# A change to a kernel

A Trainium2 kernel in raw Bass. Each change is traced through the code before it is run; then its result is given, and at the end why.

## The inputs

From the reference program:

~~~python
D_MODEL = 2048
BATCH = 1
SEQ = 256
DEPTH = 2
HEAD_DIM = 128
A_WIDTH = D_MODEL // 2
A_GROUPS = A_WIDTH // 128
CHUNK = 128
B_HEADS = (D_MODEL // 2) // HEAD_DIM
B_WIDTH = B_HEADS * HEAD_DIM
DILATED_PAIRS = ((128, 1), (512, 4), (2048, 16))
ATT_BLOCK = 128
C_HEADS = D_MODEL // HEAD_DIM
C_WIDTH = C_HEADS * HEAD_DIM
D_FF = 4 * D_MODEL
N_EVEN = (DEPTH + 1) // 2
N_ODD = DEPTH // 2
RMS_EPS = 1e-6
LN_EPS = 1e-5
kernel_name = "hybrid_gmlp_dilated_stickbreak_trunk"
_drawn_inputs = setup_inputs
def setup_inputs(seed: int = 0) -> dict:
    key = jax.random.key(seed)
    ks = jax.random.split(key, 16)
    f32 = jnp.float32
    def nrm(k, shape, scale):
        return jax.random.normal(k, shape, f32) * scale
    def gain(k, shape):
        return 1.0 + 0.02 * jax.random.normal(k, shape, f32)
    return {
        "x": jax.random.normal(ks[0], (BATCH, SEQ, D_MODEL), f32),
        "norm_pre_mix": gain(ks[1], (DEPTH, D_MODEL)),
        "norm_post_mix": gain(ks[2], (DEPTH, D_MODEL)),
        "norm_pre_ffn": gain(ks[3], (DEPTH, D_MODEL)),
        "norm_post_ffn": gain(ks[4], (DEPTH, D_MODEL)),
        "ab_w_in": nrm(ks[5], (N_EVEN, D_MODEL, 2 * A_WIDTH + 3 * B_WIDTH), D_MODEL ** -0.5),
        "sgu_ln_g": gain(ks[6], (N_EVEN, A_WIDTH)),
        "sgu_ln_b": nrm(ks[7], (N_EVEN, A_WIDTH), 0.02),
        "sgu_w": nrm(ks[8], (N_EVEN, A_GROUPS, CHUNK, CHUNK), CHUNK ** -0.5),
        "sgu_b": 1.0 + nrm(ks[9], (N_EVEN, A_GROUPS, CHUNK), 0.1),
        "ab_w_out": nrm(ks[10], (N_EVEN, A_WIDTH + B_WIDTH, D_MODEL), (A_WIDTH + B_WIDTH) ** -0.5),
        "sb_w_in": nrm(ks[11], (N_ODD, D_MODEL, 3 * C_WIDTH), D_MODEL ** -0.5),
        "sb_w_out": nrm(ks[12], (N_ODD, C_WIDTH, D_MODEL), C_WIDTH ** -0.5),
        "ffn_w1": nrm(ks[13], (DEPTH, D_MODEL, D_FF), D_MODEL ** -0.5),
        "ffn_w2": nrm(ks[14], (DEPTH, D_FF, D_MODEL), D_FF ** -0.5),
    }
def setup_inputs(seed=0):
    import zlib
    import numpy as np
    out = dict(_drawn_inputs(seed))
    spreads = {}
    factors = {'norm_post_mix': 2.941,
     'norm_pre_ffn': 3.245,
     'norm_post_ffn': 10.363,
     'sgu_ln_g': 6.931,
     'sgu_ln_b': 7.124}
    for name, (base, spread) in spreads.items():
        noise = np.random.default_rng([zlib.crc32(name.encode()), seed]).standard_normal(out[name].shape)
        drawn = base * np.exp(spread * noise) if base else spread * noise
        out[name] = __import__('jax').numpy.asarray(drawn.astype(out[name].dtype))
    for name, factor in factors.items():
        out[name] = (out[name] * factor).astype(out[name].dtype)
    return out
~~~

## The kernel

This version passes the check below. Parts that the changes do not touch are left out, as marked.

~~~python
from contextlib import ExitStack
import numpy as np
import concourse.bass as bass
from concourse import mybir
F32 = mybir.dt.float32
F32R = mybir.dt.float32r
ALU = mybir.AluOpType
ACT = mybir.ActivationFunctionType
AX = mybir.AxisListType
P = 128
T = 256
TB = T // P
D = 2048
KT = D // P
NC = 512
TICKS = KT // 2
QUARTERS = 4
RING = 4
# ... lines 19 to 21 left out
DFF = 4 * D
FGROUPS = DFF // D
HG = 4
L0_HEADS = 8
L1_GROUPS = 4
SCALE = float(P) ** -0.5
RMS_EPS = 1e-6
LN_EPS = 1e-5
TRI = 3 * P
FAR = 1e30
ROW_HALVES = [(b, slice(h * D // 2, (h + 1) * D // 2)) for b in range(TB) for h in range(2)]
U_IN0, U_OUT0, U_FFN0, U_IN1, U_OUT1, U_FFN1, UNITS = 0, 10, 14, 46, 58, 62, 94
OUT_ORDER = ([(u, s) for u in range(3) for s in range(6)] + [(u, s) for u in range(3) for s in (6, 7)]
             + [(3, s) for s in range(8)])
OUT_BUF = [0, 1, 2, 0]
OUT_POST = {20: 0, 22: 1, 24: 2}
# ... lines 38 to 49 left out
def trunk_kernel(nc, x_in, pre_mix, post_mix, pre_ffn, post_ffn, ab_w_in, ln_g, ln_b, sgu_w, sgu_b,
                 ab_w_out, sb_w_in, sb_w_out, ffn_w1, ffn_w2, shapes, out):
    ctx = ExitStack()
    with ctx:
        def sb(name, shape, dt=F32):
            return ctx.enter_context(nc.sbuf_tensor(name, shape, dt))
        def sem(name):
            return ctx.enter_context(nc.semaphore(name))
        x_sb = sb("x_sb", [P, TB, D])
        y_sb = sb("y_sb", [P, TB, D])
        act_hi = sb("act_hi", [P, KT, T], F32R)
        act_lo = sb("act_lo", [P, KT, T], F32R)
        hid_hi = sb("hid_hi", [P, KT, T], F32R)
        hid_lo = sb("hid_lo", [P, KT, T], F32R)
        w_raw = sb("w_raw", [P, QUARTERS, 4, NC])
        w_hi = sb("w_hi", [P, RING, 2, NC], F32R)
        w_lo = sb("w_lo", [P, RING, 2, NC], F32R)
        gpost = sb("gpost", [P, D])
        cst = sb("cst", [P, 3 * TRI + 3 * P])
        gpre = sb("gpre", [P, 4 * KT])
# ... lines 70 to 72 left out
        sgu_wT = sb("sgu_wT", [P, GROUPS, P])
        sgu_bb = sb("sgu_bb", [P, GROUPS, P])
        zs = sb("zs", [P, HG, TRI])
        tmp = sb("tmp", [P, HG, TRI])
        ssy = sb("ssy", [P, TB, 4])
# ... lines 78 to 83 stand in the diff
        den = sb("den", [P, 2, HG])
        rden = sb("rden", [P, 2, HG])
        ps = ctx.enter_context(nc.psum_tensor("ps", [P, 8, 512], F32))
        far_c, count_c, mask_c = (cst[:, i * TRI:(i + 1) * TRI] for i in range(3))
        ident, suffix, ones = (cst[:, 3 * TRI + i * P:3 * TRI + (i + 1) * P] for i in range(3))
        va_n = y_sb[:, 0, :].rearrange("p (b c) -> p b c", b=TB)
        uT = y_sb[:, 1, :].rearrange("p (f t) -> p f t", t=T)
        sgu_nat = v_sb[:, :, :].rearrange("p b (g j) -> p (b g) j", j=P)
        gain_rows = tmp[0:4 * KT, HG - 1, 0:P]
        relu_t, sq_t = qT, kT
        junk = tmp[:, 0:HG, :].rearrange("p h c -> p (h c)")
        lng_b, lnb_b = gpost[:, 0:A_W], gpost[:, A_W:D]
        def bank2(b):
            return ps[:, 2 * b:2 * b + 2, :]
        def bank2_tiles(b):
            return bank2(b).rearrange("p b (f t) -> p (b f) t", t=T)
        s_x = [sem(f"s_x{i}") for i in range(4)]
# ... lines 101 to 105 left out
        raw_landed = [sem(f"raw_landed{i}") for i in range(QUARTERS)]
        s_gp = sem("s_gp")
        s_out = sem("s_out")
# ... lines 109 to 114 stand in the diff
        s_half = sem("s_half")
        s_mean = sem("s_mean")
        s_pow = sem("s_pow")
        s_prepT = sem("s_prepT")
        s_prep = sem("s_prep")
        s_ssx = sem("s_ssx")
# ... lines 121 to 126 stand in the diff
        s_tr = sem("s_tr")
        s_ehi = sem("s_ehi")
        s_elo = sem("s_elo")
# ... lines 130 to 151 left out
        def _(sp):
# ... lines 153 to 210 left out
            for i, (b, half) in enumerate(ROW_HALVES):
                sp.wait_ge(s_xupd, 4 * 3 + i + 1)
                sp.dma_start(out[0, b * P:(b + 1) * P, half], x_sb[:, b, half]).then_inc(s_out, 16)
            sp.wait_ge(s_out, 64)
        @block.gpsimd
        def _(pool):
            nc.gpsimd.memset(neg_half[:, :], -0.5).then_inc(s_half, 1)
            pool.wait_ge(s_half, 1)
            done = 0
            def power(cols):
                nonlocal done
                done += 1
# ... lines 223 to 229 stand in the diff
            nc.gpsimd.affine_select(out=sgu_nat, in_=sgu_nat, compare_op=ALU.is_ge, fill=0.0, base=0,
# ... lines 231 to 241 stand in the diff
            def conv(u, t):
                act.wait_ge(raw_landed[t // 2], 16 * (u + 1))
                if not (isinstance(u, int) and 8 * u + t < RING):
                    act.wait_ge(pe_ticks, 8 * u + (t - RING + 1))
                h = 2 * (t % 2)
                nc.scalar.activation(w_hi[:, t % RING, :, :], w_raw[:, t // 2, h:h + 2, :], ACT.Copy
                                     ).then_inc(hi_ready, 1)
            def conv_at(u, t):
                if t < 4:
                    conv(u, t + 4)
                elif not (isinstance(u, int) and u == UNITS - 1):
                    conv(u + 1, t - 4)
            def unit(u, post, extras=None):
                for t in range(1, TICKS):
                    for f in (extras or {}).get(t, []):
                        f()
                    conv_at(u, t)
                post()
                if not (isinstance(u, int) and u == UNITS - 1):
                    conv(u + 1, 4)
            def unit_finished(u):
# ... lines 263 to 277 stand in the diff
                    if n:
                        act.wait_ge(semaphore, n)
            def squares_x_half(k, i):
                b, half = ROW_HALVES[i]
                if k:
                    act.wait_ge(s_xupd, 4 * (k - 1) + i + 1)
                else:
                    act.wait_ge(s_x[i], 16)
                junk_free()
# ... lines 287 to 296 stand in the diff
            def l0_copy_pT(n):
                act.wait_ge(s_pT, n + 1)
                b = 2 * (n % 2)
                nc.scalar.activation(tmp[:, b:b + 2, :], ps[:, 6:8, 0:TRI], ACT.Copy).then_inc(s_pc, 1)
            def o_hi(n, b, tile):
                act.wait_ge(s_o, n + 1)
                nc.scalar.activation(hid_hi[:, bass.ds(tile, 2), :],
                                     ps[:, 6 + b, :].rearrange("p (h t) -> p h t", t=T), ACT.Copy).then_inc(s_ohi, 1)
            def l0_extras(grp):
                return {9: [lambda: l0_exp(grp)], 13: [lambda: l0_copy_pT(2 * grp)],
                        14: [lambda: l0_copy_pT(2 * grp + 1)],
                        15: [lambda: o_hi(2 * grp, 0, 8 + 4 * grp)],
                        17: [lambda: o_hi(2 * grp + 1, 1, 8 + 4 * grp + 2)]}
            def l1_logs(b, grp):
# ... lines 311 to 317 left out
                nc.scalar.activation(t, t, ACT.Exp, scale=-1.0).then_inc(s_ab, 1)
# ... lines 319 to 324 left out
            def l1_extras(grp):
                return {4: [lambda: l1_logs(0, grp)], 6: [lambda: l1_logs(1, grp)],
                        9: [lambda: l1_weights(0, grp)], 10: [lambda: o_hi(2 * grp + 4, 0, 4 * grp)],
                        13: [lambda: l1_weights(1, grp)], 14: [lambda: o_hi(2 * grp + 5, 1, 4 * grp + 2)]}
# ... lines 329 to 359 stand in the diff
                    u, f = u0 + 8 * g + 2 * jj + par, f0 + 4 * g + 2 * jj + par
                    def post():
                        unit_finished(u)
                        nc.scalar.activation(relu_t[:, :, :], bank2_tiles(par), ACT.Relu).then_inc(f_relu, 1)
                        act.wait_ge(f_sq, f + 1)
                        nc.scalar.activation(hid_hi[:, bass.ds(8 * jj + 4 * par, 4), :], sq_t[:, :, :], ACT.Copy
                                             ).then_inc(f_hi, 1)
                    unit(u, post)
                def group_up(g):
                    with act.Fori(0, 2) as jj:
                        for par in range(2):
                            up(g, jj, par)
                with act.Fori(0, FGROUPS - 1) as g:
                    group_up(g)
                    with act.Fori(0, 2) as jj:
# ... lines 375 to 392 stand in the diff
            for i in range(2):
# ... lines 394 to 404 stand in the diff
            def gelu_u(j):
                unit_finished(2 + j)
                nc.scalar.activation(uT[:, 4 * j:4 * j + 4, :], bank2_tiles(j), ACT.Gelu).then_inc(act_post, 1)
# ... lines 408 to 413 left out
            def sgu_weights():
                act.wait_ge(s_prepT, 3)
                nc.scalar.activation(sgu_wT[:, :, :], ps[:, 6:8, :].rearrange("p b (g i) -> p (b g) i", i=P), ACT.Copy
                                     ).then_inc(s_prep, 1)
            unit(0, lambda: gelu_v(0))
            unit(1, lambda: gelu_v(1), {6: [sgu_weights]})
            for j in range(2):
# ... lines 421 to 436 stand in the diff
            steps, powers = [0], [0]
            def chain(ins):
                steps[0] += 1
                ins.then_inc(s_dve, 1)
                dve.wait_ge(s_dve, steps[0])
            def conv(u, t):
                dve.wait_ge(hi_ready, 8 * u + (t + 1))
                h = 2 * (t % 2)
                nc.vector.tensor_tensor(w_lo[:, t % RING, :, :], w_raw[:, t // 2, h:h + 2, :],
                                        w_hi[:, t % RING, :, :].bitcast(F32), ALU.subtract).then_inc(lo_ready, 1)
            def conv_at(u, t):
                if t < 4:
                    conv(u, t + 4)
                elif not (isinstance(u, int) and u == UNITS - 1):
                    conv(u + 1, t - 4)
            def unit(u, post, extras=None):
                for t in range(1, TICKS):
                    for f in (extras or {}).get(t, []):
                        f()
                    conv_at(u, t)
                post()
                if not (isinstance(u, int) and u == UNITS - 1):
                    conv(u + 1, 4)
            def unit_finished(u):
                dve.wait_ge(pe_ticks, 8 * u + 8)
            def rsqrt(dst, src, scale, eps):
# ... lines 463 to 503 stand in the diff
                nc.vector.scalar_tensor_tensor(zs[:, h, :], far_c, -(2.0 ** -(head + 1)), ps[:, 6 + h % 2, 0:TRI],
                                               ALU.mult, ALU.add).then_inc(s_zs, 1)
            def halves(t):
                return t[:, :, 0:P], t[:, :, P:TRI]
            def l0_max(grp):
                dve.wait_ge(s_zs, 4 * grp + 4)
                for i, z in enumerate(halves(zs)):
                    nc.vector.tensor_reduce(mx[:, i, :], z, AX.X, ALU.max).then_inc(s_sm, 1)
# ... lines 512 to 531 left out
            def l0_extras(grp):
                e = {2 + h: [lambda h=h: l0_scores(h, 4 * grp + h)] for h in range(4)}
                e.update({6: [lambda: l0_max(grp)], 7: [lambda: l0_less_max(grp)], 9: [lambda: l0_count(grp)],
                          10: [lambda: l0_normalise(grp)], 15: [lambda: o_lo(2 * grp, 0, 8 + 4 * grp)],
                          17: [lambda: o_lo(2 * grp + 1, 1, 8 + 4 * grp + 2)]})
                return e
# ... lines 538 to 548 left out
            def l1_extras(grp):
                e = {2 + h: [lambda h=h: l1_scores(h, grp)] for h in range(4)}
                e[5].append(lambda: l1_softplus(0, grp))
                e.update({7: [lambda: l1_exponent(0, grp)], 9: [lambda: l1_softplus(1, grp)],
                          10: [lambda: o_lo(2 * grp + 4, 0, 4 * grp)], 12: [lambda: l1_exponent(1, grp)],
                          14: [lambda: o_lo(2 * grp + 5, 1, 4 * grp + 2)]})
                return e
            def qkv_group(u, extras):
# ... lines 557 to 562 left out
                def post_v():
                    unit_finished(u + 2)
                    nc.vector.tensor_copy(v_sb[:, :, :], bank2(2)).then_inc(post_done, 1)
                for i, post in enumerate((post_q, post_k, post_v)):
                    unit(u + i, post, {t - 8 * i: f for t, f in extras.items() if 8 * i < t < 8 * i + 8})
            def out_phase(u0, extras, k):
                def post(c, t):
                    dve.wait_ge(pe_ticks, 8 * u0 + t)
                    dve.wait_ge(s_gp, 16 * k)
                    cols = slice(c * NC, (c + 1) * NC)
                    for b in (1, 0):
                        if b == 0:
                            dve.wait_ge(s_ssy, 8 * (k - 1) + 2 * c + 1)
                        ins = nc.vector.tensor_tensor(y_sb[:, b, cols], ps[:, 2 * OUT_BUF[c] + b, :], gpost[:, cols],
# ... lines 577 to 591 stand in the diff
                    u, f = u0 + 8 * g + 2 * jj + par, f0 + 4 * g + 2 * jj + par
                    def post():
                        dve.wait_ge(f_relu, f + 1)
                        nc.vector.scalar_tensor_tensor(sq_t[:, :, :], bank2_tiles(par), 0.0, relu_t[:, :, :],
                                                       ALU.max, ALU.mult).then_inc(f_sq, 1)
                        dve.wait_ge(f_hi, f + 1)
                        tiles = bass.ds(8 * jj + 4 * par, 4)
                        nc.vector.tensor_tensor(hid_lo[:, tiles, :], sq_t[:, :, :], hid_hi[:, tiles, :].bitcast(F32),
                                                ALU.subtract).then_inc(post_done, 1)
                    unit(u, post)
                def group_up(g):
# ... lines 603 to 613 stand in the diff
                    with dve.Fori(0, 2) as jj:
                        for par in range(2):
# ... lines 616 to 651 stand in the diff
                    last = nc.vector.bn_stats(bn[:, b, j, :], va_n[:, b, j * NC:(j + 1) * NC])
                last.then_inc(post_done, 1)
            def layernorm_v(step):
                if step == 0:
                    dve.wait_ge(post_done, 2)
# ... lines 657 to 659 left out
                    for b in range(TB):
                        nc.vector.tensor_scalar(va_n[:, b, :], va_n[:, b, :], bna[:, b, 0:1], rst[:, 8 + b:9 + b],
                                                ALU.subtract, ALU.mult).then_inc(s_ln, 1)
# ... lines 663 to 672 left out
            def gate(m):
# ... lines 674 to 679 left out
                nc.vector.tensor_tensor(gated, junk[:, 0:512].rearrange("p (g t) -> p g t", t=T),
                                        uT[:, 2 * m:2 * m + 2, :], ALU.mult).then_inc(s_gate, 1)
            def gate_lo(m):
                dve.wait_ge(s_ghi, m + 1)
                nc.vector.tensor_tensor(hid_lo[:, 2 * m:2 * m + 2, :], gated,
                                        hid_hi[:, 2 * m:2 * m + 2, :].bitcast(F32), ALU.subtract).then_inc(s_glo, 1)
            for j in range(2):
                unit(j, lambda j=j: stats_v(j))
            unit(2, lambda: post_u(0), {1 + i: [lambda i=i: layernorm_v(i)] for i in range(3)})
            unit(3, lambda: post_u(1))
            gates = {1: [lambda: gate(0)], 5: [lambda: gate_lo(3)]}
            for m in range(1, 4):
                gates[1 + m] = [lambda m=m: gate_lo(m - 1), lambda m=m: gate(m)]
# ... lines 693 to 707 stand in the diff
            def mm(dst, lhsT, rhs, start, stop):
                return nc.tensor.matmul(dst, lhsT, rhs, start=start, stop=stop, skip_group_check=True)
            def tick_tokens(buf, s, slot, hi, lo, ready):
                pe.wait_ge(lo_ready, ready)
                for i in range(2):
                    kt = 2 * s + i
                    for b in range(TB):
                        dst, tok = ps[:, 2 * buf + b, :], slice(b * P, (b + 1) * P)
                        mm(dst, hi[:, kt, tok], w_hi[:, slot, i, :], kt == 0, False)
                        mm(dst, hi[:, kt, tok], w_lo[:, slot, i, :], False, False)
                        last = mm(dst, lo[:, kt, tok], w_hi[:, slot, i, :], False, kt == KT - 1)
                last.then_inc(pe_ticks, 1)
            def tick_features(buf, s, slot, hi, lo, ready):
                pe.wait_ge(lo_ready, ready)
                for i in range(2):
                    kt = 2 * s + i
                    for f in range(4):
                        dst, cols = ps[:, 2 * buf + f // 2, (f % 2) * T:(f % 2 + 1) * T], slice(f * P, (f + 1) * P)
                        mm(dst, w_hi[:, slot, i, cols], hi[:, kt, :], kt == 0 and f % 2 == 0, False)
# ... lines 727 to 734 stand in the diff
                    for f in (extras or {}).get(s, []):
                        f()
                    if fresh is not None:
# ... lines 738 to 743 stand in the diff
                    pe.wait_ge(post_done, u)
                def half(j, b):
                    bank = 2 + j if j < 6 else j - 4
                    for i in range(2):
                        kt = 2 * j + i
                        last = nc.tensor.transpose(ps[:, bank, i * T + b * P:i * T + (b + 1) * P],
# ... lines 750 to 757 stand in the diff
                for j in (6, 7):
                    pe.wait_ge(s_elo, 8 * k + j - 5)
                    half(j, 0)
                    half(j, 1).then_inc(s_tr, 1)
            def l0_scores(h, head):
                if h >= 2:
                    pe.wait_ge(s_zs, head - 1)
                if h == 0:
                    pe.wait_ge(post_done, 7 + 3 * (head // 4))
# ... lines 767 to 788 left out
            def l0_extras(grp):
                e = {2 + h: [lambda h=h: l0_scores(h, 4 * grp + h)] for h in range(4)}
                e.update({13: [lambda: l0_pT(2 * grp)], 14: [lambda: l0_pT(2 * grp + 1)],
                          15: [lambda: l0_values(2 * grp, 0)], 16: [lambda: l0_values(2 * grp + 1, 1)]})
                return e
# ... lines 794 to 816 left out
            def l1_extras(grp):
                e = {2 + h: [lambda h=h: l1_scores(h, grp)] for h in range(4)}
                e.update({7: [lambda: l1_suffix(0, grp)], 10: [lambda: l1_values(0, grp)],
                          12: [lambda: l1_suffix(1, grp)], 14: [lambda: l1_values(1, grp)]})
                return e
            def qkv_group(u, extras, fresh=None):
                for i, tick in enumerate((tick_features, tick_features, tick_tokens)):
                    unit(u + i, tick, i, fresh=fresh if i == 0 else None,
                         extras={t - 8 * i: f for t, f in extras.items() if 8 * i <= t < 8 * i + 8})
            def out_phase(u0, extras, ready):
                for t, (u, s) in enumerate(OUT_ORDER):
                    for f in extras.get(t, []):
                        f()
                    if s == 0:
                        pe.wait_ge(post_done, u0 + (1 if u == 3 else 0 if u == 2 else -1))
# ... lines 832 to 859 stand in the diff
            transposes(0, 0)
            def sgu_weights():
                pe.wait_ge(s_tril, 1)
                for g in range(GROUPS):
                    last = nc.tensor.transpose(ps[:, 6 + g // 4, (g % 4) * P:(g % 4 + 1) * P], sgu_nat[:, g, :], ident)
                    if g % 4 == 3:
                        last.then_inc(s_prepT, 1)
            def mix(m):
# ... lines 868 to 872 left out
                for i in range(2):
                    g = 2 * m + i
                    for c in range(TB):
                        last = mm(ps[:, 6 + m % 2, i * T + c * P:i * T + (c + 1) * P],
# ... lines 877 to 918 left out
~~~

## The check

Each version is built for the chip and then run in the instruction-level simulator with its race detector on. The run must end, and the outputs must be finite and agree with the reference within bounds. A version can fail by a data race, a semaphore race, a deadlock, NaN or inf, wrong values, a read of memory that it has not written, or a refusal by the build. The simulator fills memory that was never written with NaN and refuses most reads of bytes that still belong to an earlier tile.

## Change 1, to the kernel above

~~~diff
--- before.py
+++ after.py
@@ -78,6 +78,7 @@
         ssx = sb("ssx", [P, TB, 2])
         rst = sb("rst", [P, 10])
         neg_half = sb("neg_half", [P, 2])
+        warm = sb("warm", [P, 2])
         bn = sb("bn", [P, TB, 2, 6])
         bna = sb("bna", [P, TB, 2])
         mx = sb("mx", [P, 2, HG])
@@ -109,6 +110,7 @@
         hi_ready = sem("hi_ready")
         lo_ready = sem("lo_ready")
         pe_ticks = sem("pe_ticks")
+        s_block0 = sem("s_block0")
         post_done = sem("post_done")
         act_post = sem("act_post")
         s_tril = sem("s_tril")
@@ -121,6 +123,7 @@
         s_ssy = sem("s_ssy")
         s_yg = sem("s_yg")
         s_ysum = sem("s_ysum")
+        s_yl = sem("s_yl")
         s_xupd = sem("s_xupd")
         s_dve = sem("s_dve")
         s_xr = sem("s_xr")
@@ -223,7 +226,8 @@
                 pool.wait_ge(s_mean, done)
                 nc.gpsimd.tensor_tensor(rst[:, cols], rst[:, cols], neg_half[:, 0:cols.stop - cols.start], ALU.pow
                                         ).then_inc(s_pow, 1)
-            rs_y, rs_x0, rs_x1, rs_ln = slice(2, 4), slice(6, 7), slice(7, 8), slice(8, 10)
+            rs_y0, rs_y1, rs_x0, rs_x1, rs_ln = (slice(2, 3), slice(3, 4), slice(6, 7), slice(7, 8), slice(8, 10))
+            rs_all = (rs_y0, rs_y1, rs_x0, rs_x1)
             power(rs_x0)
             power(rs_x1)
             pool.wait_ge(s_sguw, 16)
@@ -231,11 +235,11 @@
                                     pattern=[[0, GROUPS], [-1, P]], channel_multiplier=1).then_inc(s_tril, 1)
             power(rs_ln)
             for layer in range(LAYERS):
-                for cols in (rs_y, rs_x0, rs_x1):
+                for cols in rs_all:
                     power(cols)
                 pool.wait_ge(s_tr, 8 * (2 * layer + 2))
                 nc.gpsimd.memset(y_sb[:, :, :], 0.0).then_inc(s_y0, 1)
-                for cols in (rs_y, rs_x0, rs_x1) if layer == 0 else (rs_y,):
+                for cols in rs_all if layer == 0 else rs_all[:2]:
                     power(cols)
         @block.scalar
         def _(act):
@@ -263,15 +267,19 @@
                 act.wait_ge(pe_ticks, 8 * u + 8)
             def nothing():
                 pass
-            def evacuate(k):
+            def evacuate(k, j):
+                act.wait_ge(s_tr, 8 * k + j + 1)
+                b = 2 + j if j < 6 else j - 4
+                for i in range(2):
+                    kt = 2 * j + i
+                    last = nc.scalar.activation(act_hi[:, kt, :], ps[:, b, i * T:(i + 1) * T], ACT.Copy,
+                                                scale=gpre[:, k * KT + kt:k * KT + kt + 1])
+                last.then_inc(s_ehi, 1)
+            def fill(k, u):
                 for j in range(8):
-                    act.wait_ge(s_tr, 8 * k + j + 1)
-                    b = 2 + j if j < 6 else j - 4
-                    for i in range(2):
-                        kt = 2 * j + i
-                        last = nc.scalar.activation(act_hi[:, kt, :], ps[:, b, i * T:(i + 1) * T], ACT.Copy,
-                                                    scale=gpre[:, k * KT + kt:k * KT + kt + 1])
-                    last.then_inc(s_ehi, 1)
+                    if (k == 0 or j >= 2) and j < 5:
+                        conv(u, j)
+                    evacuate(k, j)
             squares = [0, 0]
             def junk_free():
                 for semaphore, n in zip((s_ssx, s_ssy), squares):
@@ -287,10 +295,19 @@
                 squares[0] += 1
                 nc.scalar.activation(junk[:, 0:D // 2], x_sb[:, b, half], ACT.Square,
                                      accum_out=ssx[:, b, i % 2:i % 2 + 1]).then_inc(s_ssx, 1)
-            def transition(k):
-                for i in range(4):
-                    squares_x_half(k, i)
-                evacuate(k)
+            def square_y(src, c, b):
+                junk_free()
+                squares[1] += 1
+                nc.scalar.activation(junk[:, 2 * NC:3 * NC], src, ACT.Square, accum_out=ssy[:, b, c:c + 1]
+                                     ).then_inc(s_ssy, 1)
+            def transition(k, u, source, ready):
+                for b in range(TB):
+                    ready(b)
+                    square_y(source[b], 3, b)
+                if k < 4:
+                    for i in range(4):
+                        squares_x_half(k, i)
+                    fill(k, u)
             def l0_exp(grp):
                 act.wait_ge(s_sm, 4 * grp + 4)
                 nc.scalar.activation(zs[:, :, :], zs[:, :, :], ACT.Exp).then_inc(s_ex, 1)
@@ -329,31 +346,25 @@
             def qkv_group(u, extras):
                 for i in range(3):
                     unit(u + i, nothing, {t - 8 * i: f for t, f in extras.items() if 8 * i < t < 8 * i + 8})
-            def sum_squares_y(src, c):
-                for b in range(TB):
-                    junk_free()
-                    squares[1] += 1
-                    nc.scalar.activation(junk[:, 2 * NC:3 * NC], src[b], ACT.Square, accum_out=ssy[:, b, c:c + 1]
-                                         ).then_inc(s_ssy, 1)
             def sum_squares_psum(u0, c):
                 for b in range(TB):
-                    junk_free()
                     if b:
-                        act.wait_ge(s_yg, 8 * (u0 == U_OUT1) + 2 * c + 1)
-                    squares[1] += 1
-                    nc.scalar.activation(junk[:, 2 * NC:3 * NC], ps[:, 2 * OUT_BUF[c] + b, :], ACT.Square,
-                                         accum_out=ssy[:, b, c:c + 1]).then_inc(s_ssy, 1)
-            def out_phase(u0, extras, first_post):
-                for t in range(1, 32):
+                        act.wait_ge(s_yg, 6 * (u0 == U_OUT1) + 2 * c + 1)
+                    square_y(ps[:, 2 * OUT_BUF[c] + b, :], c, b)
+            def out_phase(u0, extras, k):
+                for t in range(1, 30):
                     for f in extras.get(t, []):
                         f()
                     if t in OUT_POST:
-                        c = OUT_POST[t]
                         act.wait_ge(pe_ticks, 8 * u0 + t)
-                        sum_squares_psum(u0, c)
+                        sum_squares_psum(u0, OUT_POST[t])
                     conv_at(u0 + t // 8, t % 8)
-                unit_finished(u0 + 3)
-                sum_squares_psum(u0, 3)
+                def ready(b):
+                    if b == 0:
+                        act.wait_ge(s_block0, k)
+                    else:
+                        act.wait_ge(pe_ticks, 8 * u0 + 32)
+                transition(k, u0 + 4, [ps[:, b, :] for b in range(TB)], ready)
             def ffn(u0, layer):
                 f0 = 16 * layer
                 def up(g, jj, par):
@@ -375,18 +386,22 @@
                         for par in range(2):
                             unit(u0 + 8 * g + 4 + 2 * jj + par, nothing)
                 group_up(FGROUPS - 1)
-                for j in range(4):
-                    u = u0 + 8 * (FGROUPS - 1) + 4 + j
+                total = [junk[:, b * NC:(b + 1) * NC] for b in range(TB)]
+                u = u0 + 8 * (FGROUPS - 1) + 4
+                def ready(b, j=3):
+                    act.wait_ge(s_ysum, 8 * layer + 2 * j + b + 1)
+                for j in range(3):
                     def post(j=j):
-                        act.wait_ge(s_ysum, 4 * layer + j + 1)
-                        sum_squares_y([junk[:, b * NC:(b + 1) * NC] for b in range(TB)], j)
-                        if j == 3:
-                            after_ffn(layer)
-                    unit(u, post)
-            def after_ffn(layer):
-                if layer == 0:
-                    transition(2)
+                        for b in range(TB):
+                            ready(b, j)
+                            square_y(total[b], j, b)
+                    unit(u + j, post)
+                for t in range(1, 6):
+                    conv_at(u + 3, t)
+                transition(2 * layer + 2, u + 4, total, ready)
             act.dma_start(cst[:, 3 * TRI:], shapes[:, 3 * TRI:]).then_inc(s_id, 16)
+            act.wait_ge(s_half, 1)
+            nc.scalar.activation(warm[:, :], neg_half[:, :], ACT.Copy)
             for i, (g, l) in enumerate(((pre_mix, 0), (pre_ffn, 0), (pre_mix, 1), (pre_ffn, 1))):
                 act.dma_start(tmp[i * KT:(i + 1) * KT, HG - 1, 0:P], g[l].rearrange("(k p) -> k p", p=P)
                               ).then_inc(s_rows, 16)
@@ -394,11 +409,8 @@
                 squares_x_half(0, i)
             act.wait_ge(s_prepT, 1)
             nc.scalar.activation(gpre[:, :], ps[:, 0, 0:4 * KT], ACT.Copy).then_inc(s_prep, 1)
-            for t in range(4):
-                conv(0, t)
             act.wait_ge(s_prep, 1)
-            evacuate(0)
-            conv(0, 4)
+            fill(0, 0)
             def gelu_v(j):
                 unit_finished(j)
                 nc.scalar.activation(va_n[:, :, j * NC:(j + 1) * NC], bank2(j), ACT.Gelu).then_inc(act_post, 1)
@@ -421,16 +433,12 @@
                 unit(2 + j, lambda j=j: gelu_u(j))
             qkv_group(4, {m + 1: [lambda m=m: gate_hi(m)] for m in range(4)})
             qkv_group(7, l0_extras(0))
-            out_phase(U_OUT0, l0_extras(1), None)
-            transition(1)
-            conv(U_FFN0, 4)
+            out_phase(U_OUT0, l0_extras(1), 1)
             ffn(U_FFN0, 0)
             qkv_group(U_IN1, {})
             with act.Fori(1, L1_GROUPS) as g:
                 qkv_group(U_IN1 + 3 * g, l1_extras(g - 1))
-            out_phase(U_OUT1, l1_extras(L1_GROUPS - 1), None)
-            transition(3)
-            conv(U_FFN1, 4)
+            out_phase(U_OUT1, l1_extras(L1_GROUPS - 1), 3)
             ffn(U_FFN1, 1)
         @block.vector
         def _(dve):
@@ -463,41 +471,67 @@
                 nc.vector.tensor_scalar(dst, src, scale, eps, ALU.mult, ALU.add).then_inc(s_mean, 1)
                 powers[0] += 1
                 dve.wait_ge(s_pow, powers[0])
-            def update_x(k):
-                dve.wait_ge(s_ssy, 8 * k)
-                chain(nc.vector.tensor_reduce(rst[:, 0:2], ssy[:, :, :], AX.X, ALU.add))
-                rsqrt(rst[:, 2:4], rst[:, 0:2], 1.0 / D, RMS_EPS)
-                for b, half in ROW_HALVES:
-                    xs = x_sb[:, b, half]
-                    nc.vector.scalar_tensor_tensor(xs, y_sb[:, b, half], rst[:, 2 + b:3 + b], xs,
+            def mean_square(src, col, dst):
+                chain(nc.vector.tensor_reduce(rst[:, col:col + 1], src, AX.X, ALU.add))
+                nc.vector.tensor_scalar(rst[:, dst:dst + 1], rst[:, col:col + 1], 1.0 / D, RMS_EPS, ALU.mult, ALU.add
+                                        ).then_inc(s_mean, 1)
+                powers[0] += 1
+                return powers[0]
+            def update_x(b, power, gained):
+                dve.wait_ge(s_pow, power)
+                dve.wait_ge(s_yl, gained)
+                for i in (2 * b, 2 * b + 1):
+                    xs = x_sb[:, b, ROW_HALVES[i][1]]
+                    nc.vector.scalar_tensor_tensor(xs, y_sb[:, b, ROW_HALVES[i][1]], rst[:, 2 + b:3 + b], xs,
                                                    ALU.mult, ALU.add).then_inc(s_xupd, 1)
-            def normed_rows(k):
-                for b in range(TB):
-                    if k or b == 0:
-                        dve.wait_ge(s_ssx, max(4 * k - 2, 0) + 2 * b + 2)
-                    chain(nc.vector.tensor_reduce(rst[:, 4 + b:5 + b], ssx[:, b, :], AX.X, ALU.add))
-                    rsqrt(rst[:, 6 + b:7 + b], rst[:, 4 + b:5 + b], 1.0 / D, RMS_EPS)
+            def mean_square_x(k, b):
+                if k or b == 0:
+                    dve.wait_ge(s_ssx, max(4 * k - 2, 0) + 2 * b + 2)
+                return mean_square(ssx[:, b, :], 4 + b, 6 + b)
+            def normed_rows(k, b, power):
+                dve.wait_ge(s_pow, power)
+                for i in (2 * b, 2 * b + 1):
                     if k:
-                        dve.wait_ge(s_xupd, 4 * (k - 1) + 2 * b + 2)
-                    elif b == 0:
-                        for i in range(2):
-                            dve.wait_ge(s_x[i], 16)
-                    nc.vector.tensor_scalar(y_sb[:, b, :], x_sb[:, b, :], rst[:, 6 + b:7 + b], None, ALU.mult
+                        dve.wait_ge(s_xupd, 4 * (k - 1) + i + 1)
+                    else:
+                        dve.wait_ge(s_x[i], 16)
+                    half = ROW_HALVES[i][1]
+                    nc.vector.tensor_scalar(y_sb[:, b, half], x_sb[:, b, half], rst[:, 6 + b:7 + b], None, ALU.mult
                                             ).then_inc(s_xr, 1)
-            def evacuate(k):
+            def evacuate(k, j):
+                dve.wait_ge(s_ehi, 8 * k + j + 1)
+                b = 2 + j if j < 6 else j - 4
+                for i in range(2):
+                    kt = 2 * j + i
+                    last = nc.vector.scalar_tensor_tensor(
+                        act_lo[:, kt, :], ps[:, b, i * T:(i + 1) * T], gpre[:, k * KT + kt:k * KT + kt + 1],
+                        act_hi[:, kt, :].bitcast(F32), ALU.mult, ALU.subtract)
+                last.then_inc(s_elo, 1)
+            def fill(k, u):
                 for j in range(8):
-                    dve.wait_ge(s_ehi, 8 * k + j + 1)
-                    b = 2 + j if j < 6 else j - 4
-                    for i in range(2):
-                        kt = 2 * j + i
-                        last = nc.vector.scalar_tensor_tensor(
-                            act_lo[:, kt, :], ps[:, b, i * T:(i + 1) * T], gpre[:, k * KT + kt:k * KT + kt + 1],
-                            act_hi[:, kt, :].bitcast(F32), ALU.mult, ALU.subtract)
-                    last.then_inc(s_elo, 1)
-            def transition(k):
-                update_x(k)
-                normed_rows(k)
-                evacuate(k)
+                    if (k == 0 or j >= 2) and j < 5:
+                        conv(u, j)
+                    evacuate(k, j)
+            def transition(k, u, take):
+                def mean_y(b):
+                    dve.wait_ge(s_ssy, 8 * (k - 1) + 7 + b)
+                    return mean_square(ssy[:, b, :], b, 2 + b)
+                take(0, 0)
+                power = mean_y(0)
+                take(0, 1)
+                update_x(0, power, 2 * k - 1)
+                take(1, 0)
+                power = mean_y(1)
+                take(1, 1)
+                dve.sem_inc(post_done, 1)
+                if k == 4:
+                    update_x(1, power, 2 * k)
+                    return
+                power_x = mean_square_x(k, 0)
+                update_x(1, power, 2 * k)
+                normed_rows(k, 0, power_x)
+                normed_rows(k, 1, mean_square_x(k, 1))
+                fill(k, u)
             def l0_scores(h, head):
                 dve.wait_ge(s_sc, head + 1)
                 dve.wait_ge(s_cst, 16)
@@ -577,15 +611,21 @@
                                                       ALU.mult)
                         ins.then_inc(s_yg, 1)
                     dve.wait_ge(s_ssy, 8 * (k - 1) + 2 * c + 2)
-                    dve.wait_ge(s_yg, 8 * (k // 2) + 2 * c + 2)
+                    dve.wait_ge(s_yg, 6 * (k // 2) + 2 * c + 2)
                     dve.sem_inc(post_done, 1)
-                for t in range(1, 32):
+                for t in range(1, 30):
                     for f in extras.get(t, []):
                         f()
                     if t in OUT_POST:
                         post(OUT_POST[t], t)
                     conv_at(u0 + t // 8, t % 8)
-                post(3, 32)
+                def take(b, step):
+                    if step:
+                        cols = slice(3 * NC, 4 * NC)
+                        nc.vector.tensor_tensor(y_sb[:, b, cols], ps[:, b, :], gpost[:, cols], ALU.mult
+                                                ).then_inc(s_yl, 1)
+                        dve.wait_ge(s_yl, 2 * k - 1 + b)
+                transition(k, u0 + 4, take)
             def ffn(u0, layer):
                 f0 = 16 * layer
                 def up(g, jj, par):
@@ -603,11 +643,11 @@
                     with dve.Fori(0, 2) as jj:
                         for par in range(2):
                             up(g, jj, par)
-                def add_y(u, chunk, par, dst=None):
+                def add_y(u, chunk, par):
                     unit_finished(u)
                     dve.wait_ge(post_done, u)
                     ys = y_sb[:, :, bass.ds(chunk, NC)]
-                    return nc.vector.tensor_tensor(ys if dst is None else dst, ys, bank2(par), ALU.add)
+                    return nc.vector.tensor_tensor(ys, ys, bank2(par), ALU.add)
                 with dve.Fori(0, FGROUPS - 1) as g:
                     group_up(g)
                     dve.wait_ge(s_y0, layer + 1)
@@ -616,36 +656,51 @@
                             u = u0 + 8 * g + 4 + 2 * jj + par
                             unit(u, lambda: add_y(u, 2 * NC * jj + NC * par, par).then_inc(post_done, 1))
                 group_up(FGROUPS - 1)
-                for j in range(4):
-                    u = u0 + 8 * (FGROUPS - 1) + 4 + j
-                    def post(j=j, u=u):
-                        k = 2 * layer + 2
-                        total = junk[:, 0:2 * NC].rearrange("p (b c) -> p b c", b=TB)
-                        if j:
-                            dve.wait_ge(s_ssy, 8 * (k - 1) + 2 * j)
-                        add_y(u, j * NC, j % 2, total).then_inc(s_ysum, 1)
-                        dve.wait_ge(s_ysum, 4 * layer + j + 1)
-                        dve.wait_ge(s_gp, 16 * k)
-                        g = gpost[:, j * NC:(j + 1) * NC].unsqueeze(1).broadcast_to([P, TB, NC])
-                        nc.vector.tensor_tensor(y_sb[:, :, j * NC:(j + 1) * NC], total, g, ALU.mult
-                                                ).then_inc(post_done, 1)
-                        if j == 3:
-                            dve.wait_ge(post_done, u + 1)
-                            if layer == 0:
-                                transition(2)
-                            else:
-                                update_x(4)
-                    unit(u, post)
+                u3 = u0 + 8 * (FGROUPS - 1) + 4
+                k = 2 * layer + 2
+                total = [junk[:, b * NC:(b + 1) * NC] for b in range(TB)]
+                def complete(j, b):
+                    if j:
+                        dve.wait_ge(s_ssy, 8 * (k - 1) + 2 * (j - 1) + b + 1)
+                    nc.vector.tensor_tensor(total[b], y_sb[:, b, j * NC:(j + 1) * NC], ps[:, 2 * (j % 2) + b, :],
+                                            ALU.add).then_inc(s_ysum, 1)
+                    dve.wait_ge(s_ysum, 8 * layer + 2 * j + b + 1)
+                def gained(j, b):
+                    dve.wait_ge(s_gp, 16 * k)
+                    cols = slice(j * NC, (j + 1) * NC)
+                    return nc.vector.tensor_tensor(y_sb[:, b, cols], total[b], gpost[:, cols], ALU.mult)
+                for j in range(3):
+                    def post(j=j):
+                        unit_finished(u3 + j)
+                        dve.wait_ge(post_done, u3 + j)
+                        for b in range(TB):
+                            complete(j, b)
+                        gained(j, 0)
+                        gained(j, 1).then_inc(post_done, 1)
+                    unit(u3 + j, post)
+                for t in range(1, 6):
+                    conv_at(u3 + 3, t)
+                def take(b, step):
+                    if step == 0:
+                        if b == 0:
+                            dve.wait_ge(s_block0, k)
+                            dve.wait_ge(post_done, u3 + 3)
+                        else:
+                            unit_finished(u3 + 3)
+                        complete(3, b)
+                    else:
+                        gained(3, b).then_inc(s_yl, 1)
+                        dve.wait_ge(s_yl, 2 * k - 1 + b)
+                transition(k, u3 + 4, take)
             for i in (2, 3):
                 b, half = ROW_HALVES[i]
                 dve.wait_ge(s_x[i], 16)
                 chain(nc.vector.tensor_tensor_reduce(y_sb[:, b, half], x_sb[:, b, half], x_sb[:, b, half], 1.0, 0.0,
                                                      ALU.mult, ALU.add, ssx[:, b, i - 2:i - 1]))
-            normed_rows(0)
-            for t in range(4):
-                conv(0, t)
-            evacuate(0)
-            conv(0, 4)
+            powers_x = [mean_square_x(0, b) for b in range(TB)]
+            for b in range(TB):
+                normed_rows(0, b, powers_x[b])
+            fill(0, 0)
             def stats_v(j):
                 dve.wait_ge(act_post, j + 1)
                 for b in range(TB):
@@ -693,15 +748,11 @@
             qkv_group(4, gates)
             qkv_group(7, l0_extras(0))
             out_phase(U_OUT0, l0_extras(1), 1)
-            transition(1)
-            conv(U_FFN0, 4)
             ffn(U_FFN0, 0)
             qkv_group(U_IN1, {})
             with dve.Fori(1, L1_GROUPS) as g:
                 qkv_group(U_IN1 + 3 * g, l1_extras(g - 1))
             out_phase(U_OUT1, l1_extras(L1_GROUPS - 1), 3)
-            transition(3)
-            conv(U_FFN1, 4)
             ffn(U_FFN1, 1)
         @block.tensor
         def _(pe):
@@ -727,8 +778,22 @@
                         mm(dst, w_hi[:, slot, i, cols], lo[:, kt, :], False, False)
                         last = mm(dst, w_lo[:, slot, i, cols], hi[:, kt, :], False, kt == KT - 1)
                 last.then_inc(pe_ticks, 1)
-            def unit(u, tick, buf, hi=act_hi, lo=act_lo, fresh=None, extras=None, before=None, posts=None):
-                need = u if fresh is not None or posts == "all" else u - 1
+            def closing_ticks(buf, ready):
+                pe.wait_ge(lo_ready, ready)
+                for b in range(TB):
+                    for s in (6, 7):
+                        for i in range(2):
+                            kt = 2 * s + i
+                            dst, tok, slot = ps[:, 2 * buf + b, :], slice(b * P, (b + 1) * P), s % RING
+                            mm(dst, hid_hi[:, kt, tok], w_hi[:, slot, i, :], False, False)
+                            mm(dst, hid_hi[:, kt, tok], w_lo[:, slot, i, :], False, False)
+                            last = mm(dst, hid_lo[:, kt, tok], w_hi[:, slot, i, :], False, kt == KT - 1)
+                        if b == 1:
+                            last.then_inc(pe_ticks, 1)
+                    if b == 0:
+                        last.then_inc(s_block0, 1)
+            def unit(u, tick, buf, hi=act_hi, lo=act_lo, fresh=None, extras=None, before=None, closing=False):
+                need = u if fresh is not None else u - 1
                 if not (isinstance(need, int) and need <= 0):
                     pe.wait_ge(post_done, need)
                 for s in range(TICKS):
@@ -738,6 +803,9 @@
                         pe.wait_ge(s_elo, 8 * fresh + s + 1)
                     if before is not None:
                         before(s)
+                    if closing and s == 6:
+                        closing_ticks(buf, 8 * u + 8)
+                        break
                     tick(buf, s, s % RING, hi, lo, 8 * u + (s + 1))
             def transposes(k, u):
                 if u:
@@ -750,8 +818,9 @@
                                                    y_sb[:, b, kt * P:(kt + 1) * P], ident)
                     return last
                 for b in range(TB):
-                    pe.wait_ge(s_xr, 2 * k + b + 1)
                     for j in range(6):
+                        if j in (0, 4):
+                            pe.wait_ge(s_xr, 4 * k + 2 * b + j // 4 + 1)
                         last = half(j, b)
                         if b == 1:
                             last.then_inc(s_tr, 1)
@@ -832,28 +901,35 @@
                     if t < 6 or t in (18, 19):
                         for semaphore, value in ready(s):
                             pe.wait_ge(semaphore, value)
+                    if t == 30:
+                        closing_ticks(OUT_BUF[u], 8 * u0 + 32)
+                        break
                     tick_tokens(OUT_BUF[u], s, t % RING, hid_hi, hid_lo, 8 * u0 + t + 1)
             def ffn(u0, k):
-                def up(g, first):
+                def up(g):
                     with pe.Fori(0, 2) as jj:
                         for par in range(2):
                             unit(u0 + 8 * g + 2 * jj + par, tick_features, par)
-                def down(g):
+                def down_pairs(g):
+                    with pe.Fori(0, 2) as jj:
+                        for par in range(2):
+                            down_unit(g, jj, par)
+                def down_unit(g, jj, par, closing=False):
                     def hidden_ready(s):
                         if s % 2 == 0:
                             pe.wait_ge(post_done, u0 + 8 * g + (s // 2 + 1))
-                    with pe.Fori(0, 2) as jj:
-                        for par in range(2):
-                            unit(u0 + 8 * g + 4 + 2 * jj + par, tick_tokens, par, hid_hi, hid_lo,
-                                 before=hidden_ready)
+                    unit(u0 + 8 * g + 4 + 2 * jj + par, tick_tokens, par, hid_hi, hid_lo,
+                         before=hidden_ready, closing=closing)
                 unit(u0, tick_features, 0, fresh=k)
-                unit(u0 + 1, tick_features, 1)
-                for par in range(2):
-                    unit(u0 + 2 + par, tick_features, par)
-                down(0)
-                with pe.Fori(1, FGROUPS) as g:
-                    up(g, False)
-                    down(g)
+                for j in range(1, 4):
+                    unit(u0 + j, tick_features, j % 2)
+                down_pairs(0)
+                with pe.Fori(1, FGROUPS - 1) as g:
+                    up(g)
+                    down_pairs(g)
+                up(FGROUPS - 1)
+                for j in range(4):
+                    down_unit(FGROUPS - 1, j // 2, j % 2, closing=j == 3)
             pe.wait_ge(s_id, 16)
             pe.wait_ge(s_rows, 64)
             nc.tensor.transpose(ps[:, 0, 0:4 * KT], gain_rows, ident[0:4 * KT, 0:4 * KT]).then_inc(s_prepT, 1)
~~~

### Trace

1. Hunks in order.
- New `warm`, `s_block0`, `s_yl`.
- Pool: the joint `rs_y` power becomes `rs_y0`, `rs_y1`.
- ACT: `fill` interleaves `conv` with `evacuate`. `square_y` writes `junk[:, 1024:1536]`. `transition` squares the last y chunk per block, then the x halves. `out_phase` stops at t=29. The FFN squares go per block, with `total` a list over `junk`.
- ACT start: the warm activation, and `fill(0, 0)`.
- DVE: `mean_square`, per-block `update_x` and `normed_rows`, and a `transition` with `take`. The last `post_done` comes from `sem_inc`. `complete` and `gained` replace `add_y(..., dst)`.
- PE: `closing_ticks` on the last two ticks, finer `s_xr` waits, and split `ffn` loops.

2. `warm` is written by ACT from `neg_half` after `act.wait_ge(s_half, 1)`. Pool's memset gives that increment, so the bytes exist. The output has no printed reader. Closed.

3. Do the Pool powers match the DVE requests? DVE asks at k=0 for x0, x1; then the layernorm power; at k=1 for y0, y1, x0, x1; at k=2 for y0, y1, x0, x1; at k=3 the same; at k=4 for y0, y1. Pool's loop gives `rs_all`, the memset, then `rs_all` for layer 0 or `rs_all[:2]` for layer 1. The sequences agree.

4. Does `closing_ticks` keep `pe_ticks` whole? Inside b=1 the increment sits in the `s` loop, so s=6 and s=7 each add one: 8u+7 and 8u+8. `s_block0` adds one after block 0, reaching 1, 2, 3, 4 for k=1..4. It waits for `lo_ready` 8u+8, and the converters have passed ticks 6 and 7 of that unit by local t=3. The count closes.

5. Are weight conversions skipped or doubled? The out phase at t=29 runs `conv_at(u0+3, 5)`, which is `conv(u0+4, 1)`. `fill` for k>0 adds ticks 2, 3 and 4 at j=2, 3, 4. The FFN loop `range(1, 6)` ends at `conv(u+4, 1)` also. At k=0, `fill` covers 0 to 4. For unit 93 the guard suppresses next-unit conversions. The later `unit` starts with `conv(u, 5)`. No tick is missing.

6. Can `conv(u, 4)` in `fill` deadlock? It waits for `pe_ticks` 8u+1, so PE must run tick 0 after all transposes. Transposes j=6 and j=7 need `s_elo` 8k+1 and 8k+2, supplied by evacuations 0 and 1. Tick 0 needs `s_elo` 8k+1 and `lo_ready` 8u+1, both available. It writes banks 0 and 1, while transposes use banks 2 to 7 (j=6, 7 reuse 2, 3). No cycle appears.

7. Out-phase banks, k=1: ACT squares bank 0 after `s_block0` 1 while PE works bank 1. DVE's `mean_y(0)` waits for `s_ssy` 7, then `take(0, 1)` reads bank 0. Block 1 waits for `pe_ticks` 8·u0+32, then `s_ssy` 8 before DVE reads bank 1. Engines do not share a bank at once. `s_yg` now makes 6 per phase, matching 6·(k//2)+2c+2. `s_yl` makes 2 per transition, matching 2k−1+b.

8. FFN scratch, j=0..2: `complete(j, b)` waits for `s_ssy` 8(k−1)+2(j−1)+b+1, so ACT has finished reading `total[b]`. Its `s_ysum` value is 8·layer+2j+b+1, and ACT waits for the same one. `gained(j, 0)` has no increment of its own, but `gained(j, 1)` follows it on DVE's strict FIFO and carries `post_done`. These trips close.

9. The last FFN chunk of layer 0, k=2. The DVE order is: `complete(3, 0)`, `mean_y(0)` (waits `s_ssy` 15), `gained(3, 0)`, `update_x(0, ...)` raising `s_xupd` to 5 and 6, `complete(3, 1)`, `mean_y(1)` (waits `s_ssy` 16), `gained(3, 1)`. `total[1]` is `junk[:, 512:1024]`, and `gained(3, 1)` reads it.

10. ACT in the same span: `square_y(total[0], 3, 0)`, `square_y(total[1], 3, 1)` raising `s_ssy` to 16, then `squares_x_half(2, 0)`. That last one runs `act.wait_ge(s_xupd, 4 * (k - 1) + i + 1)`, which is 5, then `junk_free()`, then an activation into `junk[:, 0:D // 2]`, columns 0 to 1023. Is the write held until DVE has read `total[1]`?

11. The wait for `s_xupd` 5 is met by block 0's first half, issued before `complete(3, 1)`. It was met before ACT could obtain `s_ysum` 8 for block 1. `junk_free()` waits only for ACT's own counts on `s_ssx` and `s_ssy`; the latter is 16. That event also releases DVE's `mean_y(1)`. So both engines leave `s_ssy` 16: ACT goes to overwrite columns 512 to 1023, while DVE does a chained reduction and the mean scaling and then reads those columns. `s_yl` 4 and the closing `post_done` come from after the read, but ACT waits for neither here.

12. Was this closed before? The removed DVE code made the whole `gained` product, waited for `post_done`, and only then updated x, so any `s_xupd` 5 came after every read of `total`. Splitting `update_x` by block removed that. The Trainium skill's overview says the engines are independent and synchronise only through semaphores, so the different queues give no order.

13. k=1 and k=3 are free of this because their last chunk comes from PSUM, not `junk`. k=4 runs no x squares. `squares_x_half(2, 0)` also writes columns 0 to 511, whose reader `gained(3, 0)` precedes `s_xupd` 5, so only `total[1]` is exposed.

14. Forecast: counters, conversions and PSUM handovers hold, and no earlier fault was found. In the transition after layer 0's FFN, ACT's x-square scratch write and DVE's read of `total[1]` have no ordering on any schedule. A race report is expected, with corrupted y values for block 1 as its likely consequence.

Verdict before the run: it fails with a data race (chance of passing: 4 in 100).

### Result

The version failed with a data race.

~~~text
RaceCondition: Single-core race (core 0)
READ(tmp) without proper synchronization with prior op WRITE(tmp) which is Activation instruction #483, but this READ is only synchronized with Activation instructions through #482.
Prior Instruction I-1885 : ACT Activation wait:S[s_ssy]>=16 out=[dt.float32@tmp_set:[[1536, 128], [1, 1024]], dt.float32@ssx_set:[[4, 128], [1, 1]]] in=[dt.float32@x_sb_set:[[4096, 128], [1, 1024]], 0, 1, 0] func=ActivationFunctionType.Square  update:S[s_ssx]++1
Current Instruction I-3894 : DVE TensorTensor wait:S[s_gp]>=32 out=[dt.float32@y_sb_set+3584:[[4096, 128], [1, 512]]] in=[dt.float32@tmp_set+512:[[1536, 128], [1, 512]], dt.float32@gpost_set+1536:[[2048, 128], [1, 512]]] op=AluOpType.mult  update:S[s_yl]++1
~~~

## Trying a fix

Steps 9 to 11 found it. I-1885, ACT's square behind `s_ssy` 16, writes `tmp` columns 0 to 1023; I-3894 is `gained(3, 1)`, with `s_gp` 32, reading 512 columns from `tmp_set+512`. Its own `s_yl` increment is the release ACT lacks, needed only at k=2.

~~~diff
--- before.py
+++ after.py
@@ -306,4 +306,6 @@
                     square_y(source[b], 3, b)
                 if k < 4:
+                    if k == 2:
+                        act.wait_ge(s_yl, 2 * k)
                     for i in range(4):
                         squares_x_half(k, i)
~~~

`s_yl` gets two increments per transition, so 4 is `gained(3, 1)` of k=2, after both reads of `total`. DVE reaches it with `s_ssy` 15 and 16, which ACT gives before the new wait, so no cycle forms. The next `s_yl` increment belongs to k=3 and comes later. The other transitions keep their order. The main risk is a fault in layer 1 that the early stop hid, such as a left-out wait on a changed count. Chance of passing: 84 in 100.

The patched version passed the check.

The run confirms that the wait for `s_yl` 4 closes the reported pair and that no second fault stops the check; the patched version was not run on a chip. The patch cures the fault. It gives up the overlap of ACT's first x square with `mean_y(1)` and `gained(3, 1)` at k=2. Moving `update_x(0, ...)` behind `take(1, 1)` would also hold ACT, but it would take back part of the split.

## Why change 1 failed

The deciding rule is from the Trainium skill's overview: engines run in parallel and only semaphores order them. Two engines released by one count have no order between their next instructions unless another semaphore gives one. Before the change, the late increments of `s_xupd` protected the scratch, because DVE raised the first of them only after its last product. The changed code gives no order here, so a chip could multiply squares of x into block 1 of y (not run).

The trace in hindsight. Steps 9 to 11 decided it, and the message confirms the pair. Its order shows that the simulator met ACT's write before DVE's read, which supports the corruption that step 14 called likely. Step 13's limit to `total[1]` fits the offset of 512 columns. Step 8 is wrong for j=0: the wait for `s_ssy` in `complete` stands behind `if j:`, so the first chunk has none. At k=2 its columns are free of ACT's earlier x squares because DVE has already waited for `s_ssx` in `mean_square_x(1, 1)`. The patched version adds only one wait, at k=2, and its pass supports, for the checker, the counts and handovers in steps 3 to 8.

To carry over. When a whole-tile update is split per block, check every semaphore whose early counts now come before the last block's work: a scratch buffer shared with another engine may have been protected only by the old, later increment.
